# A change to a kernel

A Trainium2 kernel in raw Bass. Each change is traced through the code before it is run; then its result is given, and at the end why.

## The inputs

From the reference program:

~~~python
D_MODEL = 2048
BATCH = 1
SEQ = 256
DEPTH = 1
DEC_BATCH = 8
DEC_SEQ = 16
PAST_LEN = 128
CHUNK = 64
Q_BLOCK = 128
SPARSE_Q_BLOCK = CHUNK
MLA_HEADS = D_MODEL // 256
MLA_NOPE = 128
MLA_ROPE = 64
MLA_V = 128
KV_LORA = 512
DSA_HEADS = D_MODEL // 256
DSA_HEAD_DIM = 128
IDX_HEADS = 16
IDX_DIM = 64
TOPK_MAX = 256
N_BUCKETS = 32
MAX_DISTANCE = 128
ROPE_THETA = 10000.0
EPS = 1e-6
WIDTH_A = MLA_HEADS * MLA_V
WIDTH_B = DSA_HEADS * DSA_HEAD_DIM
MIX_WIDTH = WIDTH_A + WIDTH_B
IN_SPLITS = (MLA_HEADS * (MLA_NOPE + MLA_ROPE), KV_LORA, MLA_ROPE, WIDTH_A,
             WIDTH_B, WIDTH_B, WIDTH_B, IDX_HEADS * IDX_DIM, IDX_DIM, IDX_HEADS, WIDTH_B)
IN_WIDTH = sum(IN_SPLITS)
kernel_name = "hybrid_mla_dsa_streaming_step"
_drawn_inputs = setup_inputs
def setup_inputs(seed: int = 0) -> dict:
    key = jax.random.key(seed)
    ks = jax.random.split(key, 24)
    nrm = lambda k, shape, s=1.0: jax.random.normal(k, shape, jnp.float32) * s
    return {
        "x_prompt": nrm(ks[0], (BATCH, SEQ, D_MODEL)),
        "x_sample": nrm(ks[1], (DEC_BATCH, DEC_SEQ, D_MODEL)),
        "cache_mla_ckv": nrm(ks[2], (DEPTH, DEC_BATCH, PAST_LEN, KV_LORA)),
        "cache_mla_krope": nrm(ks[3], (DEPTH, DEC_BATCH, PAST_LEN, MLA_ROPE)),
        "cache_dsa_k": nrm(ks[4], (DEPTH, DEC_BATCH, PAST_LEN, DSA_HEADS, DSA_HEAD_DIM)),
        "cache_dsa_v": nrm(ks[5], (DEPTH, DEC_BATCH, PAST_LEN, DSA_HEADS, DSA_HEAD_DIM)),
        "cache_idx_k": nrm(ks[6], (DEPTH, DEC_BATCH, PAST_LEN, IDX_DIM)),
        "c_prompt": nrm(ks[7], (BATCH, D_MODEL)),
        "c_sample": nrm(ks[8], (DEC_BATCH, D_MODEL)),
        "w_ada": nrm(ks[9], (DEPTH, D_MODEL, 3 * D_MODEL), 0.5 * D_MODEL ** -0.5),
        "b_ada": nrm(ks[10], (DEPTH, 3 * D_MODEL), 0.02),
        "ln_gain": 1.0 + nrm(ks[11], (DEPTH, D_MODEL), 0.02),
        "w_in": nrm(ks[12], (DEPTH, D_MODEL, IN_WIDTH), D_MODEL ** -0.5),
        "mla_kv_gain": 1.0 + nrm(ks[13], (DEPTH, KV_LORA), 0.02),
        "w_uk": nrm(ks[14], (DEPTH, MLA_HEADS, MLA_NOPE, KV_LORA), KV_LORA ** -0.5),
        "w_uv": nrm(ks[15], (DEPTH, MLA_HEADS, MLA_V, KV_LORA), KV_LORA ** -0.5),
        "rel_bias": nrm(ks[16], (N_BUCKETS, DSA_HEADS), 0.5),
        "out_gain_a": 1.0 + nrm(ks[17], (DEPTH, WIDTH_A), 0.02),
        "out_gain_b": 1.0 + nrm(ks[18], (DEPTH, WIDTH_B), 0.02),
        "w_out": nrm(ks[19], (DEPTH, MIX_WIDTH, D_MODEL), MIX_WIDTH ** -0.5),
        "final_gain": 1.0 + nrm(ks[20], (D_MODEL,), 0.02),
    }
def setup_inputs(seed=0):
    import zlib
    import numpy as np
    out = dict(_drawn_inputs(seed))
    spreads = {}
    factors = {'mla_kv_gain': 7.98,
     'out_gain_a': 156.158,
     'out_gain_b': 162.162,
     'final_gain': 23.331,
     'cache_mla_ckv': 8.0,
     'cache_mla_krope': 8.0}
    for name, (base, spread) in spreads.items():
        noise = np.random.default_rng([zlib.crc32(name.encode()), seed]).standard_normal(out[name].shape)
        drawn = base * np.exp(spread * noise) if base else spread * noise
        out[name] = __import__('jax').numpy.asarray(drawn.astype(out[name].dtype))
    for name, factor in factors.items():
        out[name] = (out[name] * factor).astype(out[name].dtype)
    return out
~~~

## The kernel

This version passes the check below. Parts that the changes do not touch are left out, as marked.

~~~python
from contextlib import ExitStack
import numpy as np
import concourse.bass as bass
from concourse import mybir
F32 = mybir.dt.float32
F32R = mybir.dt.float32r
ALU = mybir.AluOpType
ACT = mybir.ActivationFunctionType
AX = mybir.AxisListType
P = 128
D = 2048
KT = D // P
NT = 3
TOK = NT * P
SEQ, DB, DS, PAST = 256, 8, 16, 128
HEADS, HD, ROPE, LORA = 8, 128, 64, 512
# ... lines 17 to 28 left out
IDX_SCALE = float(IE) ** -0.5 * float(IH) ** -0.5
# ... lines 30 to 77 stand in the diff
    "st": "T", "ss": "S", "sp": "S", "so": "O", "oa": "O", "ysq": "O",
# ... lines 79 to 81 left out
ROUNDS = [(2, 0, 3), (2, 3, 2)] + [(1, 3 * n, 3) for n in range(2)] + [(1, 6, 2)]
ROUNDS += [(0, 3 * n, 3) for n in range(2)] + [(0, 6, 2)]
def plan():
    rows = [[] for _ in UNITS]
    def put(u, *steps):
        rows[u] += steps
    def run(u, kind, n, stride=1):
        for i in range(n):
# ... lines 90 to 112 stand in the diff
    u = LAST_UNIT["misc", 0] + 1
# ... lines 114 to 129 left out
        for kind, lag in (("mp", 0), ("mt", 1), ("mv", 2)):
            if 0 <= h - lag < HEADS:
                put(u + h, (kind, h - lag))
    put(u, ("ld_krc", 0))
# ... lines 134 to 144 stand in the diff
        for kind, lag in (("sp", 1), ("st", -1), ("so", 2), ("ss", 0)):
# ... lines 146 to 156 left out
    run(u, "ysq", 8)
# ... lines 158 to 166 stand in the diff
            put(u + i, ("iacc", i - 1))
# ... lines 168 to 174 left out
    put(u - 7, ("ld_k", 0), ("ld_k", 1))
# ... lines 176 to 185 stand in the diff
                put(u + n, (kind, n - lag))
        if 2 <= n + 2 < DB:
# ... lines 188 to 216 stand in the diff
    count, table = {"S": 0, "T": 0, "O": 0}, {}
    for row in PLAN:
        for kind, i in row:
# ... lines 220 to 228 left out
    per = 2 if n < 8 else 4
# ... lines 230 to 238 left out
    eye = np.eye(P, dtype=np.float32)
# ... lines 240 to 271 left out
def program(nc, i, o, ctx):
    base = -(-nc.sbuf_base // 64) * 64
    end = base
    def fixed(name, shape, dt=F32):
        nonlocal end
        t = nc.alloc_sbuf_tensor_at(name, shape, dt, offset=end)
        end += -(-4 * int(np.prod(shape[1:])) // 64) * 64
# ... lines 279 to 287 stand in the diff
    rep = fixed("rep", [P, DB, P])
# ... lines 289 to 293 left out
    modT = fixed("modT", [P, 2, KT, 9])
    gcol = fixed("gcol", [P, 32])
# ... lines 296 to 299 left out
    stat = fixed("stat", [P, 64])
    ssq_y = fixed("ssq_y", [P, NT, 4])
    u0 = end
    def at(name, kib, shape, dt=F32):
        off = u0 + int(kib * 1024)
        assert off + 4 * int(np.prod(shape[1:])) <= 229344, name
        return nc.alloc_sbuf_tensor_at(name, shape, dt, offset=off)
    wuvT = at("wuvT", 0, [P, CB, HEADS * HD])
# ... lines 308 to 321 stand in the diff
    qrr = at("qrr", 52, [P, NT, HEADS, ROPE])
# ... lines 323 to 340 left out
    stage = at("stage", 76, [P, NT, 512])
# ... lines 342 to 357 left out
    rl = at("rl", 58, [P, 512])
# ... lines 359 to 365 stand in the diff
    vp = at("vp", 28, [P, 2, HEADS * HD])
# ... lines 367 to 370 left out
    qbd = at("qbd", 58, [P, HEADS, P])
    modG = [at("modG0", 12, [P, D // 2]), at("modG1", 58, [P, D // 2])]
    res = at("res", 28, [P, NT, D])
# ... lines 374 to 384 stand in the diff
        if name not in sems:
            sems[name] = ctx.enter_context(nc.semaphore(name))
        return sems[name]
    raw_loaded = [sem(f"raw_loaded{n}") for n in range(RAW)]
    hi_ready, lo_ready, unit_used = sem("hi_ready"), sem("lo_ready"), sem("unit_used")
    proj_free = [sem(f"proj_free{n}") for n in range(NPB)]
    full = {b: sem(f"bank_{b}_full") for b in "STO"}
    free = {b: sem(f"bank_{b}_free") for b in "STO"}
    w_in = i["w_in"][0].rearrange("(k p) n -> p k n", p=P)
# ... lines 394 to 400 stand in the diff
    def unit_sources(kind, j, k0, k1):
        ks = slice(k0, k1)
        if kind == "ada":
            return [(0, 512, w_ada[:, ks, j * 512:(j + 1) * 512])]
        if kind == "wo":
            return [(0, 512, w_out[:, ks, j * 512:(j + 1) * 512])]
        if kind == "misc":
            return [(0, 64, w_in[:, ks, KR0:KR0 + 64]), (64, 80, w_in[:, ks, KI0:KI0 + 80])]
        if kind == "qr":
# ... lines 410 to 416 stand in the diff
    landed = [16 * sum(parts[v] for v in range(u % RAW, u + 1, RAW)) for u in range(len(UNITS))]
    x_rows = [i["x_prompt"][0].rearrange("(t p) d -> p t d", p=P), i["x_sample"].rearrange("b t d -> (b t) d")]
    out_rows = {
# ... lines 420 to 424 left out
        "vb": (o["v_p"][0, 0].rearrange("(t p) h d -> p t (h d)", p=P), o["v_s"][0].rearrange("b t h d -> (b t) (h d)")),
# ... lines 426 to 432 stand in the diff
    def emptied(eng, kind, n, b=None):
        b = b or STEP_BANKS[kind][-1]
        eng.wait_ge(free[b], USES[kind, n, b] + 1)
    def moved(eng, kind, j):
# ... lines 437 to 461 stand in the diff
            for name, cols in (("y_lo", slice(0, D // 2)), ("y_hi", slice(D // 2, D))):
                sp.wait_ge(sem(name), t + 1)
                sp.dma_start(rows[:, cols], res[:, t, cols]).then_inc(sem("y_out"), 16)
        sp.wait_ge(sem("y_out"), 16 * 2 * NT)
    @block.gpsimd
    def _(pool):
        pool.memset(ones[:], 1.0).then_inc(sem("ones_set"), 1)
# ... lines 469 to 474 stand in the diff
# ... lines 475 to 499 left out
        def rk(_):
# ... lines 501 to 507 left out
            for j in range(HEADS):
                load(wcol[DS * j:DS * (j + 1), :, :],
# ... lines 510 to 517 stand in the diff
            load(wuv[:, h % 2, :], i["w_uv"][0, h], f"wuv_in{h % 2}")
# ... lines 519 to 544 left out
# ... lines 545 to 576 stand in the diff
                filled(pool, "dso", b - 1)
            load(vc[:], i["cache_dsa_v"][0, b].rearrange("s h d -> s (h d)"), "vc_in")
            load(vnew[0:DS, :], o["v_s"][0, b].rearrange("t h d -> t (h d)"), "vnew_in")
        def ld_res(_):
# ... lines 581 to 606 stand in the diff
    def _(act):
        chain = sem("act_chain")
        links = [0]
        def link(ins):
            links[0] += 1
            ins.then_inc(chain, 1)
            act.wait_ge(chain, links[0])
        def copy(out, in_, scale=1.0, func=ACT.Copy, **kw):
            return nc.scalar.activation(out, in_, func, scale=scale, **kw)
        def split(u):
# ... lines 617 to 619 left out
            if u >= SPLIT:
                act.wait_ge(unit_used, u - SPLIT + 1)
            w = per * unit_cols(kind)
            copy(w_hi[:, u % SPLIT, 0:w], raw[:, u % RAW, 0:w]).then_inc(hi_ready, 1)
        def evict(c, u):
            kind, j, per, nb = CHUNKS[c][:4]
# ... lines 626 to 650 stand in the diff
                    ins = copy(misc[:, n, :], src[:, 0:144])
# ... lines 652 to 674 left out
                    act.wait_ge(sem("xsq"), 2 * t + g)
                nc.scalar.activation(sqx[:], x_sb[:, t, g * 1024:(g + 1) * 1024], ACT.Square,
                                     accum_out=stat[:, 2 * t + g:2 * t + g + 1]).then_inc(sem("xsq"), 1)
# ... lines 678 to 720 left out
        def expo(kind, nth, e, n_parts, src=None):
# ... lines 722 to 763 left out
        def ysq(n):
# ... lines 765 to 772 left out
            nc.scalar.activation(osq[:, n % 2, :], src[:, n % 8, :], ACT.Square).then_inc(sem("osq_ready"), 1)
            if n % 8 == 7:
                filled(act, "ysq", n, "O")
# ... lines 776 to 783 stand in the diff
            act.wait_ge(sem("y_done"), n + 1)
            src = o_aT if n < 8 else o_bT
            copy(hT_hi[:, n, :], src[:, n % 8, :]).then_inc(sem("hT_hi_ready"), 1)
# ... lines 787 to 805 left out
        def ks(b):
# ... lines 807 to 809 left out
            copy(kcT[:, 0:4, 0:P], bank["T"][:].rearrange("p (h s) -> p h s", s=P)).then_inc(free["T"], 1)
        def gbc(n):
            filled(act, "gbc", n, "T")
            copy(gateB[:, n % 2, 512 * (n // 2):512 * (n // 2 + 1)], bank["T"][:]).then_inc(free["T"], 1)
        steps = {"gains": gains, "bias": bias, "xsq": xsq, "xr": xr, "xT": xT, "h": h, "ckn": ckn, "ckT": ckT, "kiT": kiT_,
                 "qrT": qrT_, "qrsT": qrsT_, "vm": vm_, "mp": mp, "mt": mt, "krc": krc_, "st": st, "ss": ss, "sp": sp,
# ... lines 816 to 831 stand in the diff
# ... lines 832 to 848 left out
    def _(dve):
        chain = sem("dve_chain")
        links = [0]
        def link(ins):
            links[0] += 1
            ins.then_inc(chain, 1)
            dve.wait_ge(chain, links[0])
        V = nc.vector
        def split(u):
            c, k = UNITS[u]
# ... lines 859 to 865 stand in the diff
            sums = stat[:, 0:6].rearrange("p (t g) -> p t g", g=2)
            link(V.tensor_reduce(stat[:, 8:11], sums, AX.X, ALU.add))
            V.tensor_scalar(stat[:, 8:11], stat[:, 8:11], 1.0 / D, EPS, ALU.mult, ALU.add).then_inc(sem("xms"), 1)
# ... lines 869 to 875 stand in the diff
            V.tensor_copy(wuvT[:, :, HD * h_:HD * (h_ + 1)],
# ... lines 877 to 892 stand in the diff
            link(V.tensor_tensor(smp, smp, modT[:, 1, kt, 1:9].unsqueeze(2).broadcast_to([P, DB, DS]), ALU.mult))
            V.tensor_tensor(smp, smp, modT[:, 0, kt, 1:9].unsqueeze(2).broadcast_to([P, DB, DS]),
                            ALU.add).then_inc(sem("h_ready"), 1)
            dve.wait_ge(sem("hT_hi_ready"), kt + 1)
            V.tensor_tensor(hT_lo[:, kt, :], xsT[:, kt, :], hT_hi[:, kt, :].bitcast(F32),
                            ALU.subtract).then_inc(sem("hT_ready"), 1)
# ... lines 899 to 907 left out
        def rotate(out, src, cos, sin, w):
# ... lines 909 to 919 left out
# ... lines 920 to 926 stand in the diff
            V.tensor_copy(kid[:, :, 1, :], misc[:, :, 64:128])
            V.tensor_scalar(wis[:], misc[:, :, 128:144], IDX_SCALE, None, ALU.mult).then_inc(sem("rk_ready"), 1)
# ... lines 929 to 943 left out
                ins = V.tensor_tensor_reduce(probs[:, e, p0:p0 + w], bank["S"][:, p0:p0 + w], mask(p0, w), 1.0,
                                             -BIG, ALU.add, ALU.max, stat[:, 40 + 2 * e + s0:41 + 2 * e + s0])
# ... lines 946 to 982 left out
            V.tensor_reduce(stat[:, 32 + 2 * e:33 + 2 * e], bank["S"][:, 0:NKEY], AX.X, ALU.max,
                            negate=True).then_inc(sem(kind + "_max"), 1)
# ... lines 985 to 1003 left out
        def y(n):
            src = o_aT if n < 8 else o_bT
            blk = src[:, n % 8, :]
# ... lines 1007 to 1013 stand in the diff
            V.tensor_tensor(hT_lo[:, n, :], src[:, n % 8, :], hT_hi[:, n, :].bitcast(F32),
                            ALU.subtract).then_inc(sem("hT_ready"), 1)
# ... lines 1016 to 1082 left out
                 "tk": tk, "kl": kl, "ks": ks, "dso": dso}
# ... lines 1084 to 1095 stand in the diff
            if u + LEAD < len(UNITS):
# ... lines 1097 to 1099 left out
                    steps[name](n)
# ... lines 1101 to 1118 stand in the diff
                                    ALU.mult).then_inc(proj_free[b], 1)
# ... lines 1120 to 1125 stand in the diff
                        link(V.tensor_reduce(stat[:, 52 + t:53 + t], ssq_y[:, t, :], AX.X, ALU.add))
                        V.tensor_scalar(stat[:, 52 + t:53 + t], stat[:, 52 + t:53 + t], 1.0 / D, EPS, ALU.mult,
                                        ALU.add).then_inc(sem("fms"), 1)
# ... lines 1129 to 1137 left out
    def _(pe):
        mm, tr = nc.tensor.matmul, nc.tensor.transpose
        def take(kind, n, b):
            if USES[kind, n, b]:
                pe.wait_ge(free[b], USES[kind, n, b])
# ... lines 1143 to 1156 stand in the diff
                    for m, w in enumerate((hi_, lo_)):
                        ins = mm(banks[0][0:66, :], cs[:, per * k + n, :], w[:, n, :], start=first and n == m == 0,
# ... lines 1159 to 1171 stand in the diff
            else:
                for blk in range(2):
                    cols = slice(P * blk, P * (blk + 1))
# ... lines 1175 to 1187 left out
        def xT(n):
            t, g = n % NT, n // NT
# ... lines 1190 to 1196 stand in the diff
            out = take("uvT", h_, "S")
            for q in range(CB):
                ins = tr(out[:, P * q:P * (q + 1)], wuv[:, h_ % 2, P * q:P * (q + 1)], eye[:])
# ... lines 1200 to 1212 stand in the diff
# ... lines 1213 to 1432 left out
        def dso(b):
# ... lines 1434 to 1437 left out
            for h_ in range(HEADS):
                cols, q = slice(HD * h_, HD * (h_ + 1)), slice(DS * h_, DS * (h_ + 1))
                mm(out[:, q], vc[:, cols], probsT[:, b % 2, q], start=True, stop=False)
                ins = mm(out[:, q], vnew[0:DS, cols], probsT[0:DS, b % 2, P + DS * h_:P + DS * (h_ + 1)],
# ... lines 1442 to 1450 stand in the diff
        steps = {"gains": gains, "bias": bias, "xT": xT, "uvT": uvT, "modT": modT_, "ckT": ckT, "kiT": kiT_, "qrT": qrT_,
                 "qrsT": qrsT_, "ukT": ukT, "kn": kn, "vm": vm_, "mp": mp, "mt": mt, "mv": mv, "ql": ql, "krc": krc_,
                 "st": st, "ss": ss, "sp": sp, "so": so, "oa": oa, "ysq": ysq, "kic": kic_, "ip": ip, "is": is_,
# ... lines 1454 to 1463 stand in the diff
# ... lines 1464 to 1480 left out
    arrays, ins, outs = {}, {}, {}
    for name in _INS:
        arrays[f"in_{name}"] = _np.ascontiguousarray(inputs[name])
        ins[name] = None
    for name, a in constants().items():
        arrays[f"in_{name}"] = _np.ascontiguousarray(a)
        ins[name] = None
    for name in ins:
        a = arrays[f"in_{name}"]
        ins[name] = nc.dram_tensor(f"in_{name}", a.shape, mybir.dt.from_np(a.dtype), kind="ExternalInput").ap()
# ... lines 1491 to 1495 left out
~~~

## The check

Each version is built for the chip and then run in the instruction-level simulator with its race detector on. The run must end, and the outputs must be finite and agree with the reference within bounds. A version can fail by a data race, a semaphore race, a deadlock, NaN or inf, wrong values, a read of memory that it has not written, or a refusal by the build. The simulator fills memory that was never written with NaN and refuses most reads of bytes that still belong to an earlier tile.

## Change 1, to the kernel above

~~~diff
--- before.py
+++ after.py
@@ -30,48 +30,69 @@
 NDELTA = 2 * SEQ
 QA0, CKV0, KR0, GA0 = 0, 1536, 2048, 2112
 QB0, KB0, VB0, QI0, KI0, WI0, GB0 = 3136, 4160, 5184, 6208, 7232, 7296, 7312
-RAW, SPLIT = 4, 3
+RAW, SPLIT = 6, 4
 LEAD = SPLIT - 1
 UCOL = 1024
 NPB = 5
-HALF = KT // 2
+GL = 4
+MQ = 4
 def chunks():
-    out = [("ada", c, 2, 1, 0, KT) for c in (0, 1, 4, 5, 2)] + [("kbh", 0, 2, NT, 0, HALF)]
-    out += [("ada", 3, 2, 1, 0, KT), ("ada", 6, 2, 1, 0, KT)] + [("kbh", 1, 2, NT, 0, HALF)]
-    out += [("ada", 7, 2, 1, 0, KT)]
-    out += [("kb", j, 2, NT, HALF, KT) for j in range(2)]
-    out += [("ckv", 0, 2, NT, 0, KT), ("misc", 0, 4, NT, 0, KT), ("qr", 0, 2, NT, 0, KT)]
-    out += [("qn", j, 4, 2, 0, KT) for j in range(4)]
-    out += [("vb", j, 2, NT, 0, KT) for j in range(2)]
-    for kind in ("ga", "qi", "qb", "gb"):
-        out += [(kind, j, 4, 2, 0, KT) for j in range(4)]
-    out += [("ada", c, 2, 1, 0, KT) for c in range(8, 12)]
-    out += [("wo", c, 2, NT, 0, KT) for c in range(4)]
+    out = [("ada", c, 2, 1) for c in (0, 4)] + [("kb", 0, 2, NT)] + [("ada", c, 2, 1) for c in (1, 5, 2, 6, 3, 7)]
+    out += [("ga", 0, 4, 2), ("ckv", 0, 2, NT), ("misc", 0, 4, NT), ("qr", 0, 2, NT)]
+    out += [("qn", j, 4, 2) for j in range(4)]
+    out += [("kb", 1, 2, NT)] + [("vb", j, 2, NT) for j in range(2)]
+    out += [("ga", j, 4, 2) for j in range(1, 4)]
+    for kind in ("qi", "qb", "gb"):
+        out += [(kind, j, 4, 2) for j in range(4)]
+    out += [("ada", c, 2, 1) for c in range(8, 12)]
+    out += [("wo", c, 2, NT) for c in range(4)]
     return out
 CHUNKS = chunks()
+CHUNK_OF = {ch[:2]: c for c, ch in enumerate(CHUNKS)}
+TAIL = 3
 def units():
-    count = [(ch[5] - ch[4]) // ch[2] for ch in CHUNKS]
-    rest = [[(c, k) for k in range(count[c])] for c in range(len(CHUNKS))]
-    by_kind = {ch[:2]: c for c, ch in enumerate(CHUNKS)}
-    out = [u for c in range(4) for u in rest[c]]
-    ada = [u for j in (2, 3, 6, 7) for u in rest[by_kind["ada", j]]]
-    keys = [u for j in range(2) for u in rest[by_kind["kbh", j]]]
-    out += ada[:ADA_AHEAD]
-    for n, u in enumerate(keys):
-        out += [u] + ada[ADA_AHEAD + 3 * n:ADA_AHEAD + 3 * n + 3]
-    out += ada[ADA_AHEAD + 3 * len(keys):]
-    return out + [u for c in range(by_kind["kb", 0], len(CHUNKS)) for u in rest[c]]
-ADA_AHEAD = 6
+    def of(kind, j):
+        c = CHUNK_OF[kind, j]
+        return [(c, k) for k in range(KT // CHUNKS[c][2])]
+    keys, gates = of("kb", 0), of("ga", 0)
+    out = of("ada", 0) + of("ada", 4)
+    for q in range(1, 4):
+        ada = of("ada", q) + of("ada", 4 + q)
+        out += ada[:6] + [keys[2 * q - 2]] + ada[6:11] + [keys[2 * q - 1]] + ada[11:]
+    out += gates[:3] + keys[6:] + gates[3:]
+    ga1, ada8 = CHUNK_OF["ga", 1], CHUNK_OF["ada", 8]
+    for c in range(CHUNK_OF["ckv", 0], ga1):
+        out += of(*CHUNKS[c][:2])
+    dense = [u for c in range(ga1, ada8) for u in of(*CHUNKS[c][:2])]
+    ada = [u for c in range(8, 12) for u in of("ada", c)]
+    for n, u in enumerate(dense):
+        out.append(u)
+        if n % 2 and len(ada) > TAIL:
+            out.append(ada.pop(0))
+    out += ada
+    for c in range(4):
+        out += of("wo", c)
+    return out
 UNITS = units()
 FIRST_UNIT = {ch[:2]: UNITS.index((c, 0)) for c, ch in enumerate(CHUNKS)}
-LAST_UNIT = {ch[:2]: UNITS.index((c, (ch[5] - ch[4]) // ch[2] - 1)) for c, ch in enumerate(CHUNKS)}
-CHUNK_OF = {ch[:2]: c for c, ch in enumerate(CHUNKS)}
-BANKS, BEFORE = [], []
-for _ch in CHUNKS:
-    _at = sum(len(x) for x in BANKS)
-    _mine = [(_at + _n) % NPB for _n in range(_ch[3])]
-    BEFORE.append([sum(x.count(_b) for x in BANKS) for _b in _mine])
-    BANKS.append(_mine)
+LAST_UNIT = {ch[:2]: UNITS.index((c, KT // ch[2] - 1)) for c, ch in enumerate(CHUNKS)}
+def banks():
+    out, before, ring = [], [], 0
+    for kind, j, _, nb in CHUNKS:
+        if kind == "ada":
+            mine = [3 + "041526378".index(str(j)) % 2 if j < 8 else 4]
+        elif (kind, j) == ("ga", 0):
+            mine = [3, 4]
+        elif nb == 2:
+            mine = [0, 1] if out[-1][0] == 2 else [2, 3]
+        else:
+            mine = [(ring + n) % NPB for n in range(nb)]
+            if kind != "kb" or j:
+                ring += nb
+        before.append([sum(x.count(b) for x in out) for b in mine])
+        out.append(mine)
+    return out, before
+BANKS, BEFORE = banks()
 STEP_BANKS = {
     "gains": "S", "bias": "O", "xT": "T", "uvT": "S", "modT": "S", "ckT": "T", "kiT": "S", "qrT": "T", "qrsT": "TO",
     "ukT": "T", "kn": "O", "vm": "O", "mp": "S", "mt": "T", "mv": "O", "ql": "O", "krc": "T",
@@ -90,23 +111,23 @@
             rows[u + stride * i].append((kind, i))
     put(0, ("ld_x", 0))
     put(1, ("ld_small", 0))
-    put(6, ("gains", 0))
-    put(7, ("bias", 0))
-    run(9, "xsq", NT)
-    put(12, ("xr", 0))
-    run(13, "xT", 12)
-    run(18, "ld_uv", 8, 2)
-    run(26, "uvT", 8, 2)
-    u = FIRST_UNIT["ada", 2] - 1
-    put(u, ("modT", 0), ("h", 0), ("h", 1))
-    run(u + 1, "h", 0)
-    for n in range(2, HALF):
-        put(u + n, ("h", n))
-    u = LAST_UNIT["ada", 7]
-    put(u, ("modT", 1), ("h", 8), ("h", 9), ("h", 10))
-    for n in range(11, KT):
-        put(u + (n - 9) // 2, ("h", n))
-    put(u + 6, ("bias_rd", 0))
+    run(4, "xsq", NT)
+    put(7, ("xr", 0))
+    run(8, "xT", NT)
+    put(12, ("gains", 0))
+    put(13, ("bias", 0))
+    for g in range(1, 4):
+        for t in range(NT):
+            put(14 + 5 * g + t, ("xT", NT * g + t))
+    for q in range(4):
+        u = LAST_UNIT["ada", MQ + q]
+        put(u, ("modT", q))
+        for n in range(MQ):
+            put(u + 1 + (n if q < 3 else n // 2), ("h", MQ * q + n))
+    put(40, ("bias_rd", 0))
+    for n in range(HEADS):
+        put(52 + 3 * n, ("ld_uv", n))
+        put(54 + 3 * n, ("uvT", n))
     u = LAST_UNIT["ckv", 0] + 1
     put(u, ("ckn", 0))
     run(u + 1, "ckT", NT)
@@ -134,11 +155,10 @@
     for n in range(HEADS):
         put(u + HEADS + n // 2, ("ld_uk", HEADS + n))
     u += HEADS + 2
-    for n in range(HEADS):
-        put(u + n // 2, ("ql", n))
+    run(u, "ql", HEADS)
     run(u, "krc", 2)
-    u += HEADS // 2
-    put(u, ("ld_ck", 0), ("ld_ck", 1), ("ld_ck", 2))
+    u += HEADS
+    put(u - 1, ("ld_ck", 0), ("ld_ck", 1), ("ld_ck", 2))
     put(u + 1, ("st", 0))
     u += 2
     for n in range(DB + 2):
@@ -158,9 +178,9 @@
     run(u + 6, "kic", 2)
     u = max(u + 8, LAST_UNIT["ga", 3] + 2)
     for i in range(8):
-        put(u + i - 1, ("ld_g", i))
+        put(max(u + i - 3, u - 1), ("ld_g", i))
         put(u + i, ("y", i))
-    assert u + 8 < LAST_UNIT["qi", 3]
+    assert u + 8 < FIRST_UNIT["qb", 0]
     u = LAST_UNIT["qi", 3] + 1
     for i in range(9):
         if i:
@@ -176,10 +196,10 @@
     put(u + 1, ("kl", 0))
     put(u + 2, ("kl", 1), ("ld_k", 2))
     put(u + 4, ("kl", 2))
-    u += len(ROUNDS)
+    u = max(u + len(ROUNDS), LAST_UNIT["qb", 3] + 1)
     put(u - 1, ("ld_kc", 0))
     put(u, ("ks", 0), ("ld_kc", 1))
-    u = max(u + 1, LAST_UNIT["qb", 3] + 1)
+    u += 1
     for n in range(DB + 2):
         for kind, lag in (("dsp", 1), ("dso", 2), ("ds", 0), ("ks", -1)):
             if 0 <= n - lag < DB and (kind, n - lag) != ("ks", 0):
@@ -188,29 +208,31 @@
             put(u + n, ("ld_kc", n + 2))
         if n < DB:
             put(u + n, ("ld_vc", n))
-    u += DB + 2
-    put(u, ("ld_v", 0))
+    u += DB
+    put(u + 2, ("ld_v", 0))
     for h in range(HEADS + 2):
         for kind, lag in (("dp", 0), ("dt", 1), ("dv", 2)):
             if 0 <= h - lag < HEADS:
                 put(u + h, (kind, h - lag))
     u += HEADS + 2
     put(u + 1, ("ld_res", 0))
-    w0 = FIRST_UNIT["wo", 0]
-    y0 = LAST_UNIT["gb", 3] + 2
-    for i in range(8):
-        put(y0 + i, ("yh", i))
-    put(u, ("ld_g", 8), ("ld_g", 9))
     for i in range(8):
         put(u + 1 + i // 2, ("ysq", 8 + i))
     for i in range(8):
-        if i >= 2:
-            put(u + 4 + i, ("ld_g", 8 + i))
-        put(u + 5 + i, ("y", 8 + i), ("yh", 8 + i))
-    assert u + 13 < w0
-    for i in range(6):
-        put(w0 - 4 + i // 2, ("gbc", i))
-    put(w0 - 1, ("gbc", 6), ("gbc", 7))
+        v = max(u + 5 + i // 2, LAST_UNIT["gb", i // 2] + (6 if i >= 6 else 2))
+        put(v - 2 - (i >= 6), ("ld_g", 8 + i))
+        put(v, ("y", 8 + i))
+    w0 = FIRST_UNIT["wo", 0]
+    assert v < w0 + 5
+    for i in range(4):
+        put(LAST_UNIT["gb", 3] + 1, ("yh", i))
+    for i in range(4, KT):
+        put(w0 + i // 2 - 2, ("yh", i))
+    for j in range(4):
+        put(u + 1 if j < 3 else w0, ("ld_gate", j))
+    put(w0, ("ld_fgain", 0))
+    for i in range(8):
+        put(u + 5 + i if i < 6 else w0 + i - 3, ("gbc", i))
     return rows
 PLAN = plan()
 def uses():
@@ -279,9 +301,10 @@
         return t
     hT_hi = fixed("hT_hi", [P, KT, TOK], F32R)
     hT_lo = fixed("hT_lo", [P, KT, TOK], F32R)
+    raw_at = end
     raw = fixed("raw", [P, RAW, UCOL])
+    w_lo = nc.alloc_sbuf_tensor_at("w_lo", [P, RAW, UCOL], F32R, offset=raw_at)
     w_hi = fixed("w_hi", [P, SPLIT, UCOL], F32R)
-    w_lo = fixed("w_lo", [P, SPLIT, UCOL], F32R)
     cs = fixed("cs", [P, KT, 66], F32R)
     eye = fixed("eye", [P, P])
     rev = fixed("rev", [P, 2, P])
@@ -308,14 +331,14 @@
     x_sb = at("x_sb", 16, [P, NT, D])
     xsT = at("xsT", 40, [P, KT, TOK])
     modA = at("modA", 64, [P, 2 * D])
-    c_sb = at("c_sb", 80, [P, D])
-    part = at("part", 16, [P, 2, NT, 512])
-    cT = at("cT", 56, [P, KT, 9])
+    c_rows = at("c_rows", 80, [P, 2, P])
+    xdiag = at("xdiag", 82, [P, NT, P])
+    cT = at("cT", 56, [P, 9, KT])
     gains_in = at("gains_in", 88, [P, P])
     relb = at("relb", 88.5, [P, HEADS])
     onehot = at("onehot", 89, [P, NDELTA])
     biasv = at("biasv", 91, [P, NDELTA])
-    wuv = at("wuv", 80, [P, 2, LORA])
+    wuv = at("wuv", 24, [P, 2, LORA])
     kvg = at("kvg", 84, [P, LORA])
     ckvn = at("ckvn", 46, [P, NT, LORA])
     misc = at("misc", 68, [P, NT, 144])
@@ -359,7 +382,7 @@
     rls = at("rls", 60, [P, 2, NKEY])
     osq = at("osq", 62, [P, 2, TOK])
     rstd_y = at("rstd_y", 65, [P, TOK])
-    gl = at("gl", 66.5, [P, 2, TOK])
+    gl = at("gl", 66.5, [P, GL, TOK])
     q_bT = at("q_bT", 46, [P, HEADS, TOK])
     kT = at("kT", 0, [P, HEADS, TOK])
     kload = at("kload", 62, [P, 2, HEADS * HD])
@@ -374,11 +397,12 @@
     gateB = at("gateB", 0, [P, 2, D])
     fgain = at("fgain", 70, [P, D])
     gtmp = at("gtmp", 52, [P, NT, 512])
-    sqf = at("sqf", 78, [P, 512])
+    sqf = at("sqf", 62, [P, 512])
     ps = [nc.alloc_psum_tensor(f"proj{n}", [P, 512], F32) for n in range(NPB)]
     bank = {n: nc.alloc_psum_tensor(f"bank{n}", [P, 512], F32) for n in "STO"}
     bias_d = nc.dram_tensor("bias_scratch", [HEADS, NDELTA], F32).ap()
     wi_d = nc.dram_tensor("wi_scratch", [P, IH], F32).ap()
+    gate_d = nc.dram_tensor("ada_gate_scratch", [18, D], F32).ap()
     g_d = nc.dram_tensor("gate_scratch", [16, P, TOK], F32).ap()
     sems = {}
     def sem(name):
@@ -394,7 +418,7 @@
     w_ada = i["w_ada"][0].rearrange("(k p) n -> p k n", p=P)
     w_out = i["w_out"][0].rearrange("(k p) n -> p k n", p=P)
     def unit_cols(kind):
-        return 144 if kind == "misc" else 512 if kind in ("ada", "ckv", "qr", "kbh", "kb", "vb", "wo") else 256
+        return 144 if kind == "misc" else 512 if kind in ("ada", "ckv", "qr", "kb", "vb", "wo") else 256
     def unit_view(t, slot, kind, per):
         n = unit_cols(kind)
         return t[:, slot, 0:per * n].rearrange("p (k n) -> p k n", n=n)
@@ -410,7 +434,7 @@
             return None
         if kind == "qn":
             return [(n * P, P, w_in[:, ks, QA0 + 192 * (2 * j + n):QA0 + 192 * (2 * j + n) + P]) for n in range(2)]
-        c0, w = {"ckv": (CKV0, 512), "kbh": (KB0, 512), "kb": (KB0, 512), "vb": (VB0, 512), "ga": (GA0, 256), "qi": (QI0, 256),
+        c0, w = {"ckv": (CKV0, 512), "kb": (KB0, 512), "vb": (VB0, 512), "ga": (GA0, 256), "qi": (QI0, 256),
                  "gb": (GB0, 256), "qb": (QB0, 256)}[kind]
         return [(0, w, w_in[:, ks, c0 + j * w:c0 + (j + 1) * w])]
     parts = [2 if CHUNKS[c][0] in ("misc", "qr", "qn") else 1 for c, _ in UNITS]
@@ -426,7 +450,7 @@
     }
     def last_unit(u):
         c, k = UNITS[u]
-        return k == (CHUNKS[c][5] - CHUNKS[c][4]) // CHUNKS[c][2] - 1
+        return k == KT // CHUNKS[c][2] - 1
     def filled(eng, kind, n, b=None):
         b = b or STEP_BANKS[kind][-1]
         eng.wait_ge(full[b], USES[kind, n, b] + 1)
@@ -437,25 +461,31 @@
         c = CHUNK_OF[kind, j]
         for b, before in zip(BANKS[c], BEFORE[c]):
             eng.wait_ge(proj_free[b], before + 1)
+    staged = [ch[:2] for ch in CHUNKS if ch[0] in ("kb", "ga", "vb", "gb")]
+    staged_count = {ch: 16 * sum(2 if x[0] in ("kb", "vb") else 1 for x in staged[:n + 1]) for n, ch in
+                    enumerate(staged)}
+    staged_out, gate_out = sem("staged_out"), sem("gate_out")
+    def stored(eng, kind, j):
+        eng.wait_ge(staged_out, staged_count[kind, j])
     block = ctx.enter_context(nc.Block())
     @block.sync
     def _(sp):
+        sp.dma_start(c_rows[:, 0, :], i["c_sample"].rearrange("j (k p) -> (j k) p", p=P)).then_inc(sem("c_in"), 16)
+        sp.dma_start(c_rows[0:KT, 1, :], i["c_prompt"].rearrange("j (k p) -> (j k) p", p=P)).then_inc(sem("c_in"), 16)
         sp.dma_start(eye[:], i["c_eye"]).then_inc(sem("eye_in"), 16)
-        sp.dma_start(c_sb[0:1, :], i["c_prompt"]).then_inc(sem("c_in"), 16)
-        sp.dma_start(c_sb[1:9, :], i["c_sample"]).then_inc(sem("c_in"), 16)
         for u, (c, k) in enumerate(UNITS):
-            kind, j, per, _, kt0, _ = CHUNKS[c]
+            kind, j, per, _ = CHUNKS[c]
             slot = u % RAW
             if u >= RAW:
-                sp.wait_ge(lo_ready, u - RAW + 1)
+                sp.wait_ge(unit_used, u - RAW + 1)
             dst = unit_view(raw, slot, kind, per)
             if kind == "qr":
                 for n in range(per):
-                    kt = kt0 + per * k + n
+                    kt = per * k + n
                     src = w_in[:, kt, QA0:QA0 + 192 * HEADS].rearrange("p (h e) -> p h e", e=192)[:, :, P:192]
                     sp.dma_start(dst[:, n].rearrange("p (h e) -> p h e", e=ROPE), src).then_inc(raw_loaded[slot], 16)
             else:
-                for at0, w, src in unit_sources(kind, j, kt0 + per * k, kt0 + per * (k + 1)):
+                for at0, w, src in unit_sources(kind, j, per * k, per * (k + 1)):
                     sp.dma_start(dst[:, :, at0:at0 + w], src).then_inc(raw_loaded[slot], 16)
         for t in range(NT):
             rows = out_rows["y"][0][:, t] if t < 2 else out_rows["y"][1]
@@ -469,6 +499,7 @@
         def load(dst, src, name):
             pool.dma_start(dst, src).then_inc(sem(name), 16)
         def ld_x(_):
+            pool.wait_ge(sem("c_in"), 32)
             load(x_sb[:, 0:2, :], x_rows[0], "x_in")
             load(x_sb[:, 2, :], x_rows[1], "x_in")
         def ld_small(_):
@@ -510,8 +541,7 @@
                      bass.AP(wi_d.tensor, 2 * j, [[IH, DS], [IH * DS, DB], [1, 2]]), "wcol_in")
         def ld_uv(h):
             if h == 0:
-                pool.wait_ge(sem("c_silu"), 1)
-                pool.wait_ge(sem("cT_pe"), 1)
+                filled(pool, "xT", 11)
                 load(kvg[:], bass.AP(i["mla_kv_gain"].tensor, 0, [[0, P], [1, LORA]]), "kvg_in")
             if h >= 2:
                 filled(pool, "uvT", h - 2)
@@ -545,32 +575,30 @@
         def ld_g(n):
             if n == 0:
                 filled(pool, "oa", 1)
-            if n >= 2:
-                pool.wait_ge(sem("y_done"), n - 1)
+            if n >= GL:
+                pool.wait_ge(sem("y_done"), n - GL + 1)
             if n == 8:
-                filled(pool, "ks", DB - 1)
-            pool.wait_ge(sem("g_out"), 16 * (n // 2 + 1))
-            load(gl[:, n % 2, :], g_d[n], f"gl_in{n % 2}")
+                filled(pool, "dt", HEADS - 1)
+            stored(pool, "ga" if n < 8 else "gb", n // 2 % 4)
+            load(gl[:, n % GL, :], g_d[n], f"gl_in{n % GL}")
         def ld_k(t):
             if t == 0:
                 pool.wait_ge(sem("y_done"), 8)
-                pool.wait_ge(sem("kb_out"), 64)
+                stored(pool, "kb", 1)
             if t >= 2:
                 filled(pool, "kl", t - 2)
             load(kload[:, t % 2, :], out_rows["kb"][0][:, t] if t < 2 else out_rows["kb"][1], f"kload_in{t % 2}")
         def ld_v(_):
-            pool.wait_ge(sem("vb_out"), 64)
+            stored(pool, "vb", 1)
             filled(pool, "dso", DB - 1)
             load(vp[:], out_rows["vb"][0], "vp_in")
-            for n in range(2):
-                load(modG[n][18:19, :], i["b_ada"][0:1, 2 * D + 1024 * n:2 * D + 1024 * (n + 1)], "modG_in")
         def ld_kc(b):
             n = NT + b
             filled(pool, *(("kl", n - 2) if n - 2 < NT else ("ks", n - 2 - NT)))
             load(kload[:, n % 2, :], i["cache_dsa_k"][0, b].rearrange("s h d -> s (h d)"), f"kload_in{n % 2}")
         def ld_vc(b):
             if b == 0:
-                pool.wait_ge(sem("vb_out"), 64)
+                stored(pool, "vb", 1)
                 pool.wait_ge(sem("nsel_ready"), NT)
                 filled(pool, "is", DB - 1)
             else:
@@ -581,26 +609,37 @@
             filled(pool, "dv", HEADS - 1)
             load(res[:, 0:2, :], x_rows[0], "res_in")
             load(res[:, 2, :], x_rows[1], "res_in")
-            load(fgain[:], bass.AP(i["final_gain"].tensor, 0, [[0, P], [1, D]]), "res_in")
+        def ld_gate(j):
+            if j == 0:
+                for n in range(2):
+                    load(modG[n][18:19, :], i["b_ada"][0:1, 2 * D + 1024 * n:2 * D + 1024 * (n + 1)], "modG_in")
+            pool.wait_ge(gate_out, 16 * (j + 1))
+            load(modG[j // 2][0:18, 512 * (j % 2):512 * (j % 2 + 1)], gate_d[:, 512 * j:512 * (j + 1)], "modG_in")
+        def ld_fgain(_):
+            stored(pool, "gb", 3)
+            load(fgain[:], bass.AP(i["final_gain"].tensor, 0, [[0, P], [1, D]]), "fgain_in")
         steps = {f.__name__: f for f in (ld_x, ld_small, bias, bias_rd, ckn, rk, ld_uv, ld_uk, ld_krc, ld_ck, ld_cn,
-                                         ld_kic, ld_g, ld_k, ld_v, ld_kc, ld_vc, ld_res)}
+                                         ld_kic, ld_g, ld_k, ld_v, ld_kc, ld_vc, ld_res, ld_gate, ld_fgain)}
         for u, (c, k) in enumerate(UNITS):
             kind, j = CHUNKS[c][:2]
-            if last_unit(u) and kind in ("kb", "vb", "ga", "gb"):
+            if last_unit(u) and (kind, j) in staged_count:
                 moved(pool, kind, j)
                 if kind in ("kb", "vb"):
                     cols = slice(512 * j, 512 * (j + 1))
-                    pool.dma_start(out_rows[kind][0][:, :, cols], stage[:, 0:2, :]).then_inc(sem(kind + "_out"), 16)
-                    pool.dma_start(out_rows[kind][1][:, cols], stage[:, 2, :]).then_inc(sem(kind + "_out"), 16)
+                    pool.dma_start(out_rows[kind][0][:, :, cols], stage[:, 0:2, :]).then_inc(staged_out, 16)
+                    pool.dma_start(out_rows[kind][1][:, cols], stage[:, 2, :]).then_inc(staged_out, 16)
                 else:
                     n = 2 * j + (8 if kind == "gb" else 0)
                     pool.dma_start(g_d[n:n + 2].rearrange("n p t -> p n t"),
-                                   stage[:, 0:2, 0:TOK]).then_inc(sem("g_out"), 16)
+                                   stage[:, 0:2, 0:TOK]).then_inc(staged_out, 16)
+            if last_unit(u) and kind == "ada" and j >= 8:
+                moved(pool, kind, j)
+                pool.dma_start(gate_d[:, 512 * (j - 8):512 * (j - 7)], stage[0:18, 2, :]).then_inc(gate_out, 16)
             for name, n in PLAN[u]:
                 if name in steps:
                     steps[name](n)
-        pool.wait_ge(sem("kb_out"), 64)
-        pool.wait_ge(sem("vb_out"), 64)
+        stored(pool, "gb", 3)
+        pool.wait_ge(gate_out, 64)
         pool.wait_ge(sem("ckv_out"), 32)
         pool.wait_ge(sem("kr_out"), 64)
     @block.scalar
@@ -626,25 +665,19 @@
             act.wait_ge(unit_used, u + 1)
             if kind == "qi" and j == 0:
                 filled(act, "oa", 1)
-            if kind == "vb":
-                act.wait_ge(sem("vb_out"), 32) if j else act.wait_ge(sem("kr_out"), 64)
-            if kind in ("ga", "gb"):
-                if kind == "ga" and j == 0:
-                    act.wait_ge(sem("vb_out"), 64)
-                else:
-                    act.wait_ge(sem("g_out"), 16 * (j + (4 if kind == "gb" else 0)))
+            if (kind, j) in staged_count:
+                n = staged.index((kind, j))
+                if n:
+                    stored(act, *staged[n - 1])
+                if (kind, j) == ("kb", 1):
+                    act.wait_ge(sem("kr_out"), 64)
+            if kind == "ada" and j >= 8:
+                act.wait_ge(gate_out, 16 * (j - 8)) if j > 8 else stored(act, "vb", 1)
             for n, b in enumerate(BANKS[c]):
                 src = ps[b]
                 if kind == "ada":
-                    dst = modA[0:18, 512 * j:512 * (j + 1)] if j < 8 else \
-                        modG[j // 10][0:18, 512 * (j % 2):512 * (j % 2 + 1)]
-                    if j == 8:
-                        filled(act, "dso", DB - 1)
+                    dst = modA[0:18, 512 * j:512 * (j + 1)] if j < 8 else stage[0:18, 2, :]
                     ins = copy(dst, src[0:18, :])
-                elif kind == "kbh":
-                    if n == j == 0:
-                        emptied(act, "xT", 11)
-                    ins = copy(part[:, j, n, :], src[:])
                 elif kind == "ckv":
                     ins = copy(ckvn[:, n, :], src[:])
                 elif kind == "misc":
@@ -776,8 +809,8 @@
                 nc.scalar.activation(rstd_y[:], bank["O"][:, 0:TOK], ACT.Sqrt, scale=1.0 / (HEADS * HD),
                                      bias=stat[:, 62:63]).then_inc(free["O"], 1)
         def y(n):
-            act.wait_ge(sem(f"gl_in{n % 2}"), 16 * (n // 2 + 1))
-            nc.scalar.activation(gl[:, n % 2, :], gl[:, n % 2, :], ACT.Silu).then_inc(sem("gl_silu"), 1)
+            act.wait_ge(sem(f"gl_in{n % GL}"), 16 * (n // GL + 1))
+            nc.scalar.activation(gl[:, n % GL, :], gl[:, n % GL, :], ACT.Silu).then_inc(sem("gl_silu"), 1)
         def yh(n):
             if n == 0:
                 act.wait_ge(unit_used, LAST_UNIT["gb", 3] + 1)
@@ -816,16 +849,19 @@
                  "ysq": ysq, "y": y, "yh": yh, "kic": kic_, "ip": ip, "is": is_, "kl": kl, "dp": dp, "dt": dt,
                  "ks": ks, "ds": ds, "dsp": dsp, "gbc": gbc}
         act.wait_ge(sem("stat_set"), 1)
-        act.wait_ge(sem("c_in"), 32)
-        nc.scalar.activation(c_sb[0:9, :], c_sb[0:9, :], ACT.Silu).then_inc(sem("c_silu"), 1)
-        act.wait_ge(sem("cT_ready"), 1)
-        copy(cs[:, :, 0:9], cT[:]).then_inc(sem("cs_hi"), 1)
+        copy(stat[:, 63:64], stat[:, 61:62], func=ACT.Silu)
+        act.wait_ge(sem("cT_pe"), 1)
+        flat = cT[:].rearrange("p j k -> p (j k)")
+        copy(flat[:, KT:9 * KT], bank["S"][:, 0:P], func=ACT.Silu)
+        link(copy(flat[:, 0:KT], bank["S"][:, P:P + KT], func=ACT.Silu))
+        act.wait_ge(sem("cs_zero"), 1)
+        copy(cs[:, :, 0:9], cT[:].rearrange("p j k -> p k j")).then_inc(sem("cs_hi"), 1)
         for u in range(LEAD):
             split(u)
         for u, (c, k) in enumerate(UNITS):
             if u + LEAD < len(UNITS):
                 split(u + LEAD)
-            if last_unit(u) and CHUNKS[c][0] not in ("kb", "wo"):
+            if last_unit(u) and CHUNKS[c][0] != "wo":
                 evict(c, u)
             for name, n in PLAN[u]:
                 if name in steps:
@@ -859,7 +895,7 @@
             kind, j, per = CHUNKS[c][:3]
             dve.wait_ge(hi_ready, u + 1)
             w = per * unit_cols(kind)
-            V.tensor_tensor(w_lo[:, u % SPLIT, 0:w], raw[:, u % RAW, 0:w], w_hi[:, u % SPLIT, 0:w].bitcast(F32),
+            V.tensor_tensor(w_lo[:, u % RAW, 0:w], raw[:, u % RAW, 0:w], w_hi[:, u % SPLIT, 0:w].bitcast(F32),
                             ALU.subtract).then_inc(lo_ready, 1)
         def xr(_):
             dve.wait_ge(sem("xsq"), 2 * NT)
@@ -869,7 +905,7 @@
             dve.wait_ge(sem("xrms"), 1)
             link(V.reciprocal(stat[:, 12:15], stat[:, 12:15]))
             for t in range(NT):
-                V.tensor_scalar(x_sb[:, t, :], x_sb[:, t, :], stat[:, 12 + t:13 + t], None,
+                V.tensor_scalar(xdiag[:, t, :], eye[:], stat[:, 12 + t:13 + t], None,
                                 ALU.mult).then_inc(sem("xs_ready"), 1)
         def uvT(h_):
             filled(dve, "uvT", h_, "S")
@@ -877,16 +913,16 @@
                           bank["S"][:].rearrange("p (k v) -> p k v", v=HD)).then_inc(free["S"], 1)
         def modT_(n):
             filled(dve, "modT", n)
-            half = modT[:, :, HALF * n:HALF * (n + 1), :]
-            V.tensor_copy(half, bank["S"][:, 0:2 * HALF * 9].rearrange("p (a k j) -> p a k j", a=2, j=9)
+            part = modT[:, :, MQ * n:MQ * (n + 1), :]
+            V.tensor_copy(part, bank["S"][:, 0:2 * MQ * 9].rearrange("p (a k j) -> p a k j", a=2, j=9)
                           ).then_inc(free["S"], 1)
             emptied(dve, "modT", n)
             emptied(dve, "gains", 0)
-            link(V.scalar_tensor_tensor(out=half[:, 1], in0=half[:, 1], scalar=1.0, in1=gcol[:, HALF * n:HALF * (n + 1)]
-                                        .unsqueeze(2).broadcast_to([P, HALF, 9]), op0=ALU.add, op1=ALU.mult))
+            link(V.scalar_tensor_tensor(out=part[:, 1], in0=part[:, 1], scalar=1.0, in1=gcol[:, MQ * n:MQ * (n + 1)]
+                                        .unsqueeze(2).broadcast_to([P, MQ, 9]), op0=ALU.add, op1=ALU.mult))
         def h(kt):
-            if kt == 0:
-                emptied(dve, "xT", 11)
+            if kt % MQ == 0:
+                emptied(dve, "xT", NT * (kt // MQ) + NT - 1)
             smp = xsT[:, kt, SEQ:TOK].rearrange("p (b t) -> p b t", t=DS)
             V.tensor_scalar(xsT[:, kt, 0:SEQ], xsT[:, kt, 0:SEQ], modT[:, 1, kt, 0:1], modT[:, 0, kt, 0:1],
                             ALU.mult, ALU.add)
@@ -920,7 +956,7 @@
             return V.tensor_tensor(out[..., 32:64], t[2], t[3], ALU.add)
         def rk(_):
             moved(dve, "misc", 0)
-            dve.wait_ge(sem("kb_out"), 64)
+            stored(dve, "ga", 0)
             link(rotate(krd[:, :, 0, :], misc[:, :, 0:ROPE], cossin[:, 0], cossin[:, 1], NT * 32))
             V.tensor_copy(krd[:, :, 1, :], krd[:, :, 0, :])
             V.tensor_copy(kid[:, :, 0, :], misc[:, :, 64:128])
@@ -1007,7 +1043,7 @@
             link(V.scalar_tensor_tensor(out=blk, in0=blk, scalar=gcol[:, KT + n:KT + n + 1], in1=rstd_y[:],
                                         op0=ALU.mult, op1=ALU.mult))
             dve.wait_ge(sem("gl_silu"), n + 1)
-            V.tensor_tensor(blk, blk, gl[:, n % 2, :], ALU.mult).then_inc(sem("y_done"), 1)
+            V.tensor_tensor(blk, blk, gl[:, n % GL, :], ALU.mult).then_inc(sem("y_done"), 1)
         def yh(n):
             src = o_aT if n < 8 else o_bT
             dve.wait_ge(sem("hT_hi_ready"), KT + n + 1)
@@ -1084,12 +1120,8 @@
         link(V.memset(stat[:], 0.0))
         V.memset(stat[:, 62:63], EPS).then_inc(sem("stat_set"), 1)
         V.memset(cs[:].bitcast(F32), 0.0).then_inc(sem("cs_zero"), 1)
-        dve.wait_ge(sem("cT_pe"), 1)
-        link(V.tensor_copy(cT[:].rearrange("p k j -> p (k j)"), bank["S"][:, 0:KT * 9]))
-        dve.wait_ge(sem("cs_zero"), 1)
-        V.tensor_copy(stat[:, 63:64], stat[:, 61:62]).then_inc(sem("cT_ready"), 1)
         dve.wait_ge(sem("cs_hi"), 1)
-        V.tensor_tensor(cs[:, :, 9:18], cT[:], cs[:, :, 0:9].bitcast(F32), ALU.subtract).then_inc(sem("cs_ready"), 1)
+        V.tensor_tensor(cs[:, :, 9:18], cT[:].rearrange("p j k -> p k j"), cs[:, :, 0:9].bitcast(F32), ALU.subtract).then_inc(sem("cs_ready"), 1)
         for u in range(LEAD):
             split(u)
         for u, (c, k) in enumerate(UNITS):
@@ -1101,18 +1133,11 @@
             if not last_unit(u):
                 continue
             kind, j = CHUNKS[c][:2]
-            if kind == "kb":
-                dve.wait_ge(unit_used, u + 1)
-                moved(dve, "kbh", j)
-                if j:
-                    dve.wait_ge(sem("kb_out"), 32)
-                for t, b in enumerate(BANKS[c]):
-                    V.tensor_tensor(stage[:, t, :], ps[b][:], part[:, j, t, :], ALU.add).then_inc(proj_free[b], 1)
             if kind == "wo":
                 cols = slice(512 * j, 512 * (j + 1))
                 dve.wait_ge(unit_used, u + 1)
                 if j == 0:
-                    dve.wait_ge(sem("res_in"), 48)
+                    dve.wait_ge(sem("res_in"), 32)
                 emptied(dve, "gbc", 7)
                 for t, b in enumerate(BANKS[c]):
                     V.tensor_tensor(gtmp[:, t, :], ps[b][:], gateB[:, t // 2, cols],
@@ -1120,6 +1145,8 @@
                     dve.wait_ge(proj_free[b], BEFORE[c][t] + 1)
                     V.tensor_tensor(res[:, t, cols], res[:, t, cols], gtmp[:, t, :],
                                     ALU.add).then_inc(sem("res_ready"), 1)
+                if j == 0:
+                    dve.wait_ge(sem("fgain_in"), 16)
                 for t in range(NT):
                     dve.wait_ge(sem("fsq"), NT * j + t + 1)
                     if j == 3:
@@ -1143,14 +1170,16 @@
             return bank[b]
         def products(u):
             c, k = UNITS[u]
-            kind, j, per, nb, kt0, kt1 = CHUNKS[c]
+            kind, j, per, nb = CHUNKS[c]
             pe.wait_ge(lo_ready, u + 1)
-            hi_, lo_ = unit_view(w_hi, u % SPLIT, kind, per), unit_view(w_lo, u % SPLIT, kind, per)
+            hi_, lo_ = unit_view(w_hi, u % SPLIT, kind, per), unit_view(w_lo, u % RAW, kind, per)
             first, final = k == 0, last_unit(u)
             banks = [ps[b] for b in BANKS[c]]
             def clear(n):
                 if first and BEFORE[c][n]:
                     pe.wait_ge(proj_free[BANKS[c][n]], BEFORE[c][n])
+            if (kind, j) in (("kb", 0), ("ga", 0)) or kind == "wo":
+                pe.wait_ge(sem("hT_ready"), per * (k + 1) + (KT if kind == "wo" else 0))
             if kind == "ada":
                 clear(0)
                 for n in range(per):
@@ -1159,13 +1188,11 @@
                                  stop=final and n == per - 1 and m == 1)
             elif nb == NT:
                 ncol = unit_cols(kind)
-                if (kind, j) in (("kbh", 0), ("kb", 0), ("wo", 0)):
-                    pe.wait_ge(sem("hT_ready"), kt0 + per * (k + 1) + (KT if kind == "wo" else 0))
                 for t in range(NT):
                     rows = slice(P * t, P * (t + 1))
                     clear(t)
                     for n in range(per):
-                        kt = kt0 + per * k + n
+                        kt = per * k + n
                         for m, (a, w) in enumerate(((hT_hi, hi_), (hT_hi, lo_), (hT_lo, hi_))):
                             ins = mm(banks[t][:, 0:ncol], a[:, kt, rows], w[:, n, :], start=first and n == m == 0,
                                      stop=final and n == per - 1 and m == 2)
@@ -1190,7 +1217,8 @@
             pe.wait_ge(sem("xs_ready"), NT)
             out = take("xT", n, "T")
             for q in range(4):
-                ins = tr(out[:, P * q:P * (q + 1)], x_sb[:, t, P * (4 * g + q):P * (4 * g + q + 1)], eye[:])
+                ins = mm(out[:, P * q:P * (q + 1)], x_sb[:, t, P * (4 * g + q):P * (4 * g + q + 1)], xdiag[:, t, :],
+                         start=True, stop=True)
             ins.then_inc(full["T"], 1)
         def uvT(h_):
             pe.wait_ge(sem(f"wuv_in{h_ % 2}"), 16 * (h_ // 2 + 1))
@@ -1200,13 +1228,13 @@
             ins.then_inc(full["S"], 1)
         def modT_(n):
             pe.wait_ge(sem("const_in"), 16 * 7)
-            for j in (0, 1, 4, 5) if n == 0 else (2, 3, 6, 7):
-                moved(pe, "ada", j)
+            moved(pe, "ada", n)
+            moved(pe, "ada", MQ + n)
             out = take("modT", n, "S")
             for a in range(2):
-                for q in range(HALF):
-                    m = (a * HALF + q) * 9
-                    col = a * D + P * (HALF * n + q)
+                for q in range(MQ):
+                    m = (a * MQ + q) * 9
+                    col = a * D + P * (MQ * n + q)
                     ins = mm(out[:, m:m + 9], modA[0:19, col:col + P], modsel[0:19, 0:9], start=True, stop=True)
             ins.then_inc(full["S"], 1)
         def ckT(t):
@@ -1442,9 +1470,7 @@
                          start=False, stop=True)
             ins.then_inc(full["O"], 1)
         def gbc(n):
-            if n == 0:
-                pe.wait_ge(sem("modG_in"), 32)
-            moved(pe, "ada", 8 + n // 2)
+            pe.wait_ge(sem("modG_in"), 16 * (3 + n // 2))
             out = take("gbc", n, "T")
             mm(out[:], modsel[0:19, 9 + P * (n % 2):9 + P * (n % 2 + 1)], modG[n // 4][0:19, 512 * (n // 2 % 2):512 * (n // 2 % 2 + 1)],
                start=True, stop=True).then_inc(full["T"], 1)
@@ -1454,10 +1480,9 @@
                  "iacc": iacc, "kl": kl, "ks": ks, "dp": dp, "dt": dt, "dv": dv, "ds": ds, "dsp": dsp, "dso": dso,
                  "gbc": gbc}
         pe.wait_ge(sem("eye_in"), 16)
-        pe.wait_ge(sem("c_silu"), 1)
-        for kt in range(KT):
-            ins = tr(bank["S"][:, 9 * kt:9 * kt + 9], c_sb[0:9, P * kt:P * (kt + 1)], eye[0:9, 0:9])
-        ins.then_inc(sem("cT_pe"), 1)
+        pe.wait_ge(sem("c_in"), 32)
+        tr(bank["S"][:, 0:P], c_rows[:, 0, :], eye[:])
+        tr(bank["S"][:, P:P + KT], c_rows[0:KT, 1, :], eye[0:KT, 0:KT]).then_inc(sem("cT_pe"), 1)
         pe.wait_ge(sem("cs_ready"), 1)
         pe.wait_ge(sem("ones_set"), 1)
         for u in range(len(UNITS)):
~~~

### Trace

1. Inventory, in the diff's order.
   - Constants: `RAW, SPLIT = 6, 4`, `GL = 4`, `MQ = 4`. The unit list is rewritten, with `ada` 8..11 interleaved into the dense chunks. `banks()` assigns the projection banks by hand.
   - Plan: new rows for `xsq`, `xT`, `modT` (four parts), `ld_uv`, `uvT`, `ql`, `ld_g`, `y`, `yh`, `gbc`. New steps are `ld_gate` and `ld_fgain`.
   - SBUF: `w_lo` aliases `raw`. `c_rows`, `xdiag` and a new `cT` shape appear. `wuv` moves to 24, `gl` has 4 slots, `sqf` moves to 62, and `part` and `c_sb` are gone. DRAM gains `gate_d`.
   - Semaphores: `staged_out` and `gate_out` replace `kb_out`, `vb_out`, `g_out`. `fgain_in` is split from `res_in`, and `modG_in` now also counts the gate loads.
   - SP waits on `unit_used`. ACT evicts `ada` 8..11 into `stage[0:18, 2, :]`. PE multiplies `x_sb` by `xdiag`.

2. Fixed space. Before, 4+3+3 slots of 4096 B made 40960 B. After, `raw` has 6 and `w_hi` has 4 slots, again 40960 B. `u0` does not move and nothing grows past the limit.

3. Is the `w_lo` alias ordered? DVE writes `w_lo[:, u % RAW]` over `raw` of the same unit after `hi_ready` u+1, so ACT's read is done. SP refills slot u%6 only after `unit_used` u-5, so unit u-6 has been consumed. Element-wise in place, same bytes, same offsets. For u=6, SP waits for `unit_used` 1. Closed.

4. Start of the kernel. PE transposes `c_rows` into S columns 0..127 and 128..143. ACT waits `cT_pe`, applies Silu into `flat`, and its `link` waits for the second copy; ACT is strict FIFO. `cs_hi` and then `cs_ready` gate PE, so `gains`, the next user of S, comes after ACT's reads. `cT` at 56 lies under `xsT`, whose writers follow PE's `xT`, after `cs_ready`. Closed.

5. `xT`. `mm(out, x_sb, xdiag)` gives x.T times diag, which is the scaled transpose. `xdiag` is 82..83.5 KiB, `c_rows` 80..81 and `kvg` 84..86, all disjoint. `wuv` at 24..28 lies in `x_sb`; `filled(pool, "xT", 11)` closes that.

6. Does `kb` 0 eviction into `stage` (76..82) hit `modA` (64..80)? `modT` 3 is the last PE reader, issued at the last unit of `ada` 7. ACT waits for `unit_used` of a later unit, and matmuls complete in program order. Ordered.

7. Projection banks. `ada` alternates 3,4 in the order 0,4,1,5,2,6,3,7; `kb` 0 uses 0..2; `ga` 0 uses [3,4] after `ada` 7; later two-bank chunks use [0,1] and [2,3] while `ada` 8..11 keep 4. Each bank is taken in `CHUNKS` order, so `BEFORE` agrees with the unit order.

8. `staged_out`. The list is kb0, ga0, kb1, vb0, vb1, ga1.., and each eviction does `stored(act, *staged[n - 1])`, so the stores behind successive counts are serial: 32, 48, 80. `gate_out` is serial too, because `act.wait_ge(gate_out, 16 * (j - 8))` precedes each eviction. These counts have one meaning.

9. `modG_in`. Pool issues two `b_ada` loads and then one load per `ld_gate`, all with `then_inc(sem("modG_in"), 16)`. The plan puts `ld_gate` 0, 1 and 2 in the one row u+1.
   - Dense has 60 units and `ada` 32. An `ada` unit follows every odd n until 3 are left, so 29 are interleaved. `ada` 10's last unit is number 24, after n=47, before `gb` finishes and long before row u+1.
   - Thus `gate_out` 16, 32 and 48 may all be reached when Pool arrives at u+1. Its three waits then pass at once and five loads are in flight together on one semaphore.

10. PE's `gbc(0)` does `pe.wait_ge(sem("modG_in"), 16 * (3 + n // 2))`, which is 48, out of 80 then outstanding. Can increments other than those of the `b_ada` loads and gate 0 reach 48? Nothing on Pool waits between the loads for an earlier one to land. The Trainium skill, "DMA: Bandwidth & Descriptors", says that two in-flight DMAs sharing a semaphore can fill each other's count and that DMAs are not ordered by their queue. Gate 1's increments can stand in for gate 0's, leaving `modG[0][0:18, 0:512]` not landed when PE reads it. `gbc(2)` at 64 has the same doubt with gate 2. The old wait for 32 was for the whole total. This is a semaphore race.

11. `gl` and `fgain`. `gl` is 4 × 384 × 4 = 6144 B, so it covers 66.5..72.5 KiB; formerly it ended at 69.5. `fgain` covers 70..78. Slot 2 is 69.5..71 and slot 3 is 71..72.5. What holds the fgain load back?
   - With L the last `gb` 3 unit, three `ada` units follow and w0 = L+4. `y` 14 and 15 are at no earlier than L+6 = w0+2, with loads three rows before, w0-1 at the earliest.
   - `ld_fgain` at w0 does only `stored(pool, "gb", 3)`. The last `ld_g` waits `y_done` 12. Neither waits for `y` 14 or 15.
   - So the fgain DMA writes bytes that ACT's Silu and DVE's multiply still use, and that the loads of slots 2 and 3 may still be writing. This is a data race, met at w0.

12. Remaining waits. `wo` unit k needs `hT_ready` 16+2(k+1). `yh` 2k and 2k+1 stand at row w0+k-2 for k≥2; at k=7 that is w0+5, after `y` 14 at w0+2. ACT's split there needs `unit_used` w0+5, whose product needs `yh` up to 9 at w0+2. No cycle. `res_in` 32 and `fgain_in` 16 are each the full total.

13. Weighing. Two faults stand. The `modG_in` wait is at `gbc(0)`, row u+5. The row u is roughly 20 rows past the last `qb` unit and w0 roughly 28, so u+5 comes before w0. The fgain overlap comes at w0. Both are fixed by the code rather than by values. The semaphore fault should be met first, with the fgain/gl data race as the near alternative.

Verdict before the run: it fails with a semaphore race (chance of passing: 4 in 100).

### Result

The version failed with a semaphore race.

~~~text
SemaphoreRace: PE (I-9255) waits for semaphore $165 modG_in >= 48, which can be met by Pool (I-955) (incremented it to 16), Pool (I-956) (incremented it to 32), Pool (I-958) (incremented it to 48) and also by Pool (I-958) (incremented it to 48), Pool (I-960) (incremented it to 64), Pool (I-962) (incremented it to 80): on hardware the wait may pass after either.
~~~

## Trying a fix

Step 10 found it: PE's modG_in >= 48 can be reached with Pool I-958, I-960 and I-962 instead of I-955, I-956 and I-958. Each gate slice needs its own count. Step 11's fgain overwrite of gl also stands; that load needs y_done 16, in a later row.

~~~diff
--- before.py
+++ after.py
@@ -231,5 +231,5 @@
     for j in range(4):
         put(u + 1 if j < 3 else w0, ("ld_gate", j))
-    put(w0, ("ld_fgain", 0))
+    put(max(v, w0), ("ld_fgain", 0))
     for i in range(8):
         put(u + 5 + i if i < 6 else w0 + i - 3, ("gbc", i))
@@ -613,9 +613,10 @@
             if j == 0:
                 for n in range(2):
-                    load(modG[n][18:19, :], i["b_ada"][0:1, 2 * D + 1024 * n:2 * D + 1024 * (n + 1)], "modG_in")
+                    load(modG[n][18:19, :], i["b_ada"][0:1, 2 * D + 1024 * n:2 * D + 1024 * (n + 1)], "modG_in0")
             pool.wait_ge(gate_out, 16 * (j + 1))
-            load(modG[j // 2][0:18, 512 * (j % 2):512 * (j % 2 + 1)], gate_d[:, 512 * j:512 * (j + 1)], "modG_in")
+            load(modG[j // 2][0:18, 512 * (j % 2):512 * (j % 2 + 1)], gate_d[:, 512 * j:512 * (j + 1)], f"modG_in{j}")
         def ld_fgain(_):
             stored(pool, "gb", 3)
+            pool.wait_ge(sem("y_done"), 16)
             load(fgain[:], bass.AP(i["final_gain"].tensor, 0, [[0, P], [1, D]]), "fgain_in")
         steps = {f.__name__: f for f in (ld_x, ld_small, bias, bias_rd, ckn, rk, ld_uv, ld_uk, ld_krc, ld_ck, ld_cn,
@@ -1471,5 +1472,5 @@
             ins.then_inc(full["O"], 1)
         def gbc(n):
-            pe.wait_ge(sem("modG_in"), 16 * (3 + n // 2))
+            pe.wait_ge(sem(f"modG_in{n // 2}"), 48 if n < 2 else 16)
             out = take("gbc", n, "T")
             mm(out[:], modsel[0:19, 9 + P * (n % 2):9 + P * (n % 2 + 1)], modG[n // 4][0:19, 512 * (n // 2 % 2):512 * (n // 2 % 2 + 1)],
~~~

Every modG wait now asks for its semaphore's whole total: 48 for both bias rows and slice 0, 16 for each later slice. The fgain load follows the last use of gl. Pool reaches its new wait after both final ld_g loads, and DVE needs fgain_in only at the end of wo 0, so no cycle appears. Three semaphores are added. The main risk is a second overlap in left-out lines, hidden by the first stop. Chance of passing: 72 in 100.

The patched version passed the check.

The patched version passes and no longer meets the reported race; it was not run on a chip. Separate counts cure that fault. No run tested the `fgain` hunk alone, and it gives up loading `fgain` while the last `y` steps run. Whether the load needs a later row turns on v, which rests partly on left-out lines. With v at w0+2 or w0+3, both last `ld_g` steps come before `ld_fgain` in row w0 or earlier, so the `y_done` wait would serve there and "in a later row" overstates the need. With v at w0+4, which the assert also allows, those `ld_g` steps would stand behind the wait, and the later row would be needed.

## Why change 1 failed

The Trainium skill's page "DMA: Bandwidth & Descriptors" gives the rule: DMAs in flight together on one semaphore can fill each other's count, so only the full total of those in flight proves that the data landed. Before the change `modG_in` carried only the two bias rows, awaited at their total, and ACT wrote the gate rows itself. A chip could let PE read part of `modG` before it lands.

The trace in hindsight. The forecast was right. Steps 9 and 10 decided it, and their recount holds: 60 dense units, 29 interleaved `ada` units, and `ada` 10 finished after n=47.

No run showed step 11's second fault on its own. By the code it is real: `ld_fgain` at w0 waits for neither `y` 14 nor `y` 15, which stand at w0+2 or later. In the patched version it waits for `y_done` 16, which DVE's multiply in `y` 15 supplies, so the load follows every use of `gl`.

To carry over. Where several DMA loads count on one semaphore, list every load that can be in flight at each wait. A wait for a partial sum is sound only where each increment that it does not count is ordered after the wait or after the increments that it counts.
